# A change to a kernel

A Trainium2 kernel in raw Bass. Each change is traced through the code before it is run; then its result is given, and at the end why.

## The inputs

From the reference program:

~~~python
D_MODEL = 1024
BATCH = 1
SEQ = 1024
DEPTH = 2
DEC_BATCH = 8
DEC_SEQ = 1
PAST_LEN = 1024
PAGE_SIZE = 128
N_A_LAYERS = DEPTH // 2
N_B_LAYERS = DEPTH - N_A_LAYERS
D_RNN = D_MODEL
LRU_HEADS = 8
LRU_BLOCK = D_RNN // LRU_HEADS
LRU_CONV_W = 4
LRU_C = 8.0
N_HEADS = 16
HEAD_DIM = 64
N_KV_HEADS = 4
GROUP = N_HEADS // N_KV_HEADS
Q_WIDTH = N_HEADS * HEAD_DIM
L_CMP = 32
D_CMP = 16
CMP_HIDDEN = 128
L_SEL = 64
TOP_N = 8
WINDOW = 512
Q_BLOCK = 128
ROT_DIM = HEAD_DIM // 4
ROPE_THETA = 500000.0
N_KV_SLOTS = 4
D_FF = 3 * D_MODEL
FFN_CONV_W = 3
N_MOD = 6
EPS = 1e-6
NEG_INF = -1e30
FORCED_SCORE = 1e6
kernel_name = 'hawk_nsa_yoco_decode_step'
~~~

The reference program's inputs, by name, type and shape:

~~~text
x_prompt: float32 [1, 1024, 1024]
x_sample: float32 [8, 1, 1024]
c_prompt: float32 [1, 1024]
c_sample: float32 [8, 1024]
cache_nsa_kv: float32 [80, 128, 4, 4, 64]
page_table: int32 [8, 8]
state_nsa_win: float32 [8, 512, 2, 4, 64]
state_lru_h: float32 [1, 8, 1024]
state_lru_conv: float32 [1, 8, 3, 1024]
state_ffn_conv: float32 [2, 8, 2, 6144]
w_mod: float32 [2, 1024, 6144]
b_mod: float32 [2, 6144]
g_norm: float32 [2, 4, 1024]
w_lru_in: float32 [1, 1024, 2048]
b_lru_in: float32 [1, 2048]
w_lru_conv: float32 [1, 4, 1024]
b_lru_conv: float32 [1, 1024]
w_lru_gate: float32 [1, 2, 8, 128, 128]
b_lru_gate: float32 [1, 2, 1024]
lru_lambda: float32 [1, 1024]
w_lru_out: float32 [1, 1024, 1024]
g_kv: float32 [1024]
w_mod_kv: float32 [1024, 2048]
b_mod_kv: float32 [2048]
w_kv: float32 [1024, 1536]
pe_cmp: float32 [2, 32, 64]
w_cmp1: float32 [2, 2048, 128]
b_cmp1: float32 [2, 128]
w_cmp2: float32 [2, 128, 64]
w_nsa_qg: float32 [1, 1024, 1072]
w_nsa_out: float32 [1, 1024, 1024]
w_ffn_in: float32 [2, 1024, 6144]
w_ffn_conv: float32 [2, 3, 6144]
b_ffn_conv: float32 [2, 6144]
w_ffn_out: float32 [2, 3072, 1024]
~~~

## The kernel

This version passes the check below. Parts that the changes do not touch are left out, as marked.

~~~python
import numpy as np
import concourse.bass as bass
from concourse import mybir
F32 = mybir.dt.float32
F32R = mybir.dt.float32r
I32 = mybir.dt.int32
ALU = mybir.AluOpType
ACT = mybir.ActivationFunctionType
AXX = mybir.AxisListType.X
ds = bass.ds
P = 128
D = 1024
KT = D // P
# ... lines 14 to 16 left out
NCH = 3
CH = TOK // NCH
NC = 1 + NS
# ... lines 20 to 23 left out
PAIRS = 4
# ... lines 25 to 64 left out
def build(nc, a, o):
    base = 16512
    at = [base]
    def sb(name, shape, dt=F32, offset=None):
        size = 4 * int(np.prod(shape[1:]))
        if offset is None:
            offset = at[0]
            at[0] += (size + 31) // 32 * 32
        return nc.alloc_sbuf_tensor_at(name, shape, dt, offset=offset).ap()
# ... lines 74 to 78 left out
    w_raw = [sb(f"w_raw{i}", [P, 1024]) for i in range(2)]
    w_hi = [sb(f"w_hi{i}", [P, 1024], F32R) for i in range(2)]
    w_lo = [sb(f"w_lo{i}", [P, 1024], F32R) for i in range(2)]
    modT = sb("modT", [P, 112, NC])
    vec = sb("vec", [P, NV])
    spots = {"ident": at[0]}
    ident = sb("ident", [P, P])
    spots["rms"] = at[0]
    rms = sb("rms", [P, TOK])
    spots["cos"] = at[0]
    cosT = sb("cosT", [P, TOK])
    sinT = sb("sinT", [P, TOK])
    ts = sb("ts", [P, KT, NS])
    misc = sb("misc", [P, 8])
    deps, zero, one = misc[:, 0:1], misc[:, 1:2], misc[:, 2:3]
    ones = one.broadcast_to([P, P])
    mark, dmark, pmark = misc[0:1, 3:4], misc[0:1, 4:5], misc[0:1, 5:6]
    k_new = sb("k_new", [P, 2, 2, NS])
    spots["v_new"] = at[0]
    v_new = sb("v_new", [NS, 2, 256])
# ... lines 99 to 105 stand in the diff
    rst = sb("rst", [P, KT + 1], offset=spots["v_new"] + 1664)
    assert at[0] <= 229368, at[0]
    def view(name, region, shape, dt=F32, at_byte=0):
        assert at_byte + 4 * int(np.prod(shape[1:])) <= REG * 5
        return sb(name, shape, dt, offset=reg[region] + at_byte)
# ... lines 111 to 121 left out
    OS = [view("o_lo", 2, [P, KT, TOK], F32R), view("o_hi", 3, [P, KT, TOK], F32R)]
# ... lines 123 to 127 left out
    G = [view("g_hi", 1, [P, PAIRS, TOK], F32R), view("g_lo", 1, [P, PAIRS, TOK], F32R, REG // 2)]
# ... lines 129 to 142 left out
    def kvbuf(name, shape, dt, off):
        return view(name, 0, shape, dt, off)
    K2 = [kvbuf("k2_k", [P, 8, 4, 64], F32, 0), kvbuf("k2_v", [P, 8, 4, 64], F32, 8192)]
    KH = [kvbuf("k_sel", [P, 2, NPR], F32, 16384), kvbuf("k_win", [P, 2, NPR], F32, 24576)]
    VT = [kvbuf("v_sel", [P, QT, 256], F32, 49152), kvbuf("v_win", [P, QT, 256], F32, 57344)]
    kb = [kvbuf(f"kb{i}", [P, WIDE], F32, 33024 + 4192 * i) for i in range(2)]
    kx = kvbuf("kx", [P, WIDE], F32, 33024 + 2 * 4192)
    perm = kvbuf("perm", [P, P], F32, 65536)
    aw = [wbase]
    def awbuf(name, shape, dt=F32):
        ap = sb(name, shape, dt, offset=aw[0])
# ... lines 154 to 156 left out
    selm = awbuf("selm", [P, 4, QT, 16])
    gtok = awbuf("gtok", [P, QT, 48])
    gsmp = awbuf("gsmp", [NS, 48])
    wmask = awbuf("wmask", [P, 640])
# ... lines 161 to 167 stand in the diff
    RING = 32
    ring = [kvbuf(f"ring{h}", [P, RING * P], F32, 32768 * h) for h in range(2)]
    pbuf = [kvbuf(f"pbuf{i}", [P, NPR], F32, 4096 * i) for i in range(2)]
    C = pack([("w1k", [P, 16, P], F32), ("w1v", [P, 16, P], F32), ("w2", [P, 2, 64], F32), ("pe", [P, 64], F32),
# ... lines 172 to 174 left out
              ("cm", [P, 8], F32), ("cs", [P, 8], F32), ("ct", [P, 4, P], F32)], 3)
    C["b1c"] = misc[:, 6:8]
    OC = view("oc", 2, [P, KT, TOK])
# ... lines 178 to 205 left out
    sw1v = sb("sw1v", [P, 16, P], offset=aw0 + 16384)
    qpad = [qp0, qp1]
    shid = sb("shid", [P, 2, 4, 64], offset=aw0)
    s_w = sb("s_w", [P, 513], offset=aw0 + 3776 + 2 * 8192)
    PA = nc.alloc_psum_tensor("PA", [P, NCH, 512], F32).ap()
    PB = nc.alloc_psum_tensor("PB", [P, NCH, 512], F32).ap()
    both = nc.alloc_psum_tensor("PCD", [P, 2, 512], F32).ap()
    PC, PD = both[:, 0, :], both[:, 1, :]
    PS = [PA, PB]
    S = {}
    def sem(n):
        if n not in S:
            S[n] = nc.alloc_semaphore(n)
        return S[n]
# ... lines 220 to 224 left out
        return modT[:, PLACE[slot] * KT + c, 0:1]
    def mrows(slot):
        return modT[:, PLACE[slot] * KT:(PLACE[slot] + 1) * KT, :]
    def msamp(slot):
# ... lines 229 to 244 stand in the diff
        rows_of(pe, n * 16 + 16, PC)
        if p == 0 and isinstance(c, int) and c == 0:
            return
# ... lines 248 to 265 stand in the diff
        g = 64 if slot == 13 else (4 * (slot // 6) + {1: 0, 2: 1, 4: 2, 5: 3}[slot % 6]) * KT
        dve.scalar_tensor_tensor(m, m, 0.0 if slot % 6 in (2, 5) else 1.0, vb("g_norm", g, KT, NC), ALU.add, ALU.mult)
        dve.drain()
    def mod_load(sp, p, tiles=mt):
        after(sp, sem("md_rows"), p)
        t = p * 2 + FIRST
        src = a["mw"][t:t + 2] if isinstance(p, int) else a["mw"][ds(t, 2)]
        sp.dma_start(tiles, src.rearrange("t p n -> p t n")).then_inc(sem("mt_in"), 16)
# ... lines 274 to 280 left out
    def v(name, c):
        if isinstance(c, int):
            return vec[:, VC[name] + c:VC[name] + c + 1]
        return vec[:, ds(c + VC[name], 1)]
    def vb(name, c, n, inner):
        return vec[:, VC[name] + c:VC[name] + c + n].unsqueeze(2).broadcast_to([P, n, inner])
# ... lines 287 to 296 left out
    def square(act, n, k, src):
# ... lines 298 to 300 left out
        act.activation(c3(out) if src.ndim == 3 else out, src, ACT.Square).then_inc(sem("nsq_ready"), 1)
# ... lines 302 to 309 left out
    def stats(pe, n, evicted):
        warm(pe, PC, {1: 12, 3: 26, 5: 12, 7: 16}[n])
        pe.wait_ge(*evicted)
# ... lines 313 to 319 left out
        if n < 7:
            after(pe, sem("md_add"), 9 if n == 1 else 0)
# ... lines 322 to 335 left out
    def ffn_act(act, l):
        E0, D0, t0 = FFN_EV[l], FFN_DONE[l], (T_FFN0, T_FFN1)[l]
        act.wait_ge(sem("x_spill"), (64, 192)[l])
        def pair(c, p, mod):
            n = c * PAIRS + (p + FT * l)
            for b, u in enumerate(("ua", "ub")):
                if p == 0:
                    act.wait_ge(sem("tile_done"), c * 16 + (D0 + b + 1) - 8 * (0 if isinstance(c, int) and c == 0 else 1))
# ... lines 344 to 348 left out
                act.activation(c3(F[u][:, 2:2 + WIDE]), PS[(D0 + b) % 2][:, :, 0:CW], ACT.Copy).then_inc(sem("ev_act"), 1)
# ... lines 350 to 353 left out
        def first_sums():
            for n in range(KT):
                act.wait_ge(sem("tile_done"), D0 + 10 + n + 1)
                act.activation(c3(O0[:, n, :]), PS[(D0 + n) % 2][:, :, 0:CH], ACT.Copy).then_inc(sem("sum_out"), 1)
# ... lines 358 to 366 left out
    def ffn_dve(dve, l):
# ... lines 368 to 387 left out
        def conv(c, p, n, f):
            for b, (u, z) in enumerate(((F["ua"], F["za"]), (F["ub"], F["zb"]))):
# ... lines 390 to 393 left out
                if last:
# ... lines 395 to 399 left out
                    dve.tensor_tensor(u[:, 2 + 2 * CW:2 + TOK], ps[:, 2, 0:TOK - 2 * CW], rms[:, 2 * CW:TOK],
                                      ALU.mult).then_inc(sem("ev_act"), 1)
                    dve.drain()
                else:
                    dve.wait_ge(sem("ev_act"), (c * 8 + (FFN_EV[l] + 2 * p + b + 1)))
# ... lines 405 to 430 left out
        def last_gated(p, n, f):
            dve.wait_ge(sem("gelu_ready"), n + 1)
            for i in range(NCH):
                cs = slice(i * CH, (i + 1) * CH)
# ... lines 435 to 444 left out
                dve.tensor_tensor(G[1][:, p, cs], F["g32"][:, cs], G[0][:, p, cs].bitcast(F32),
                                  ALU.subtract).then_inc(sem("g_third" if i < NCH - 1 else "g_ready"), 1)
        def sums_out(c, first):
            for n in range(KT):
                dve.wait_ge(sem("tile_done"), c * 16 + (D0 + 10 + n + 1 if not (first == "last") else D0 + 8 + n + 1))
                ps = PS[(D0 + n) % 2][:, :, 0:CH]
                dst = c3(O0[:, n, :])
                dve.tensor_tensor(dst, dst, ps, ALU.add).then_inc(sem("sum_out"), 1)
# ... lines 453 to 456 left out
        def chunk(c):
            for p in range(PAIRS):
                n = c * PAIRS + (p + FT * l)
                f = c * PAIRS + p
                conv(c, p, n, f)
                if p == 0 and not (isinstance(c, int) and c < 2):
                    sums_out(c - 1, False)
                elif p == 0 and c == 1:
                    dve.wait_ge(sem("tile_done"), D0 + 10 + KT)
                if isinstance(c, int) and c == CHUNKS - 1 and p == PAIRS - 1:
                    last_gated(p, n, f)
# ... lines 468 to 474 stand in the diff
            chunk(c)
        chunk(CHUNKS - 1)
        if l == 0:
            prepare(dve, 5)
# ... lines 479 to 482 left out
    def ffn_pe(pe, tile, norm_tiles, l):
        t0 = (T_FFN0, T_FFN1)[l]
        E0, V0, D0 = FFN_EV[l], 48 * l, FFN_DONE[l]
        def products(ws, ps, acts, k, w0, first, last):
            whi, wlo = w_hi[ws], w_lo[ws]
            for n, (w, x) in enumerate(((whi, acts[0]), (whi, acts[1]), (wlo, acts[0]))):
                for c in range(NCH):
                    mm = pe.matmul(PS[ps][:, c, 0:CH], w[:, w0:w0 + P], x[:, k, c * CH:(c + 1) * CH],
                                   start=(first and n == 0), stop=(last and n == 2))
            return mm
        def up(c, p, w, ws=None):
            for b in range(2):
                pe.wait_ge(sem("w_split"), w + b + 1)
                if p == 1 and not (isinstance(c, int) and c == 0):
                    pe.wait_ge(sem("sum_out"), c * 8 + (V0 + b - 1))
                else:
                    pe.wait_ge(sem("ev_act"), c * 8 + (E0 + 2 * p + b - 1))
                tile(None, ws if ws and b == 0 else (t0 + b) % 2, (D0 + b) % 2, HB, width=CW)
        def down(c, w, last_chunk=False):
            if last_chunk:
                pe.wait_ge(sem("w_split"), w + 1)
                pe.wait_ge(sem("g_ready"), c * PAIRS + (3 + FT * l))
                for b in range(2):
                    pe.wait_ge(sem("ev_act"), c * 8 + (E0 + b + 7))
# ... lines 507 to 510 left out
                for i in range(NCH):
                    if i < NCH - 1:
                        pe.wait_ge(sem("g_third"), 2 * l + i + 1)
                    else:
                        pe.wait_ge(sem("g_ready"), c * PAIRS + (4 + FT * l))
# ... lines 516 to 521 left out
            else:
                pe.wait_ge(sem("g_ready"), c * PAIRS + (PAIRS + FT * l))
            for d in range(1 if last_chunk else 0, 4):
                pe.wait_ge(sem("w_split"), w + d + 1)
                for b in range(2):
                    if d == 0:
                        pe.wait_ge(sem("ev_act"), c * 8 + (E0 + b + 9))
                    else:
                        pe.wait_ge(sem("sum_out"), c * 8 + (V0 + 2 * d + b - 1))
                    tile(None, (t0 + d) % 2, (D0 + b) % 2, G, K=PAIRS, kw=256, off=b * P)
        for p in range(PAIRS):
# ... lines 533 to 540 left out
        def chunk(c, mod):
# ... lines 542 to 546 left out
            for p in range(1, PAIRS):
                up(c, p, w + 4 + 2 * p)
                if mod:
                    ffn_mod(pe, c, p)
# ... lines 551 to 557 stand in the diff
    VAL = (6, 7, 10, 11)
    KV_EV, KV_DONE = 72, 120
    def aux_uses():
        use, at_use = {}, 0
# ... lines 562 to 567 left out
    PCD = [PC, PD]
    def kv_act(act):
# ... lines 570 to 575 left out
        for n in range(12):
# ... lines 577 to 584 left out
            act.activation(c3(kb[n % 2]), PS[n % 2][:, :, 0:CW], ACT.Copy).then_inc(sem("ev_act"), 1)
# ... lines 586 to 595 left out
    def kv_pe(pe, tile, norm_tiles, first_tiles):
# ... lines 597 to 613 left out
        for n in range(2, 12):
            pe.wait_ge(sem("w_split"), T_KV + n + 1)
            pe.wait_ge(sem("ev_act"), KV_EV + n - 1)
# ... lines 617 to 625 left out
    def kv_dve(dve):
        dve.tensor_copy(csil2, csil)
        dve.tensor_copy(fold2, fold).then_inc(sem("csil_kept"), 1)
        dve.drain()
        dve.wait_ge(sem("rms_out"), 2)
        def scaled(n):
            k = kb[n % 2]
            dve.wait_ge(sem("ev_act"), KV_EV + n + 1)
# ... lines 634 to 638 left out
        def used(n):
            kind, t = n // 2, n % 2
            if kind < 2:
                for half in range(2):
                    for par in range(2):
                        src = kb[n % 2][half * 64:half * 64 + 64, 0:NPR].rearrange("p (n m two) -> p m n two", m=8, two=2)
                        cp = dve.tensor_copy(K2[kind][par * 64:par * 64 + 64, :, 2 * t + half, :], src[:, :, :, par])
                cp.then_inc(sem("kb_used"), 1)
            elif n in ROT:
# ... lines 648 to 651 left out
                for c in range(3):
                    u = USE[n] + c
                    dve.wait_ge(sem("aux_done"), u + 1)
                    cs = slice(c * CH, (c + 1) * CH)
                    dve.tensor_tensor(kx[:, cs], PCD[u % 2][:, 0:CH], sinT[:, cs], ALU.mult).then_inc(sem("aux_used"), 1)
# ... lines 657 to 662 left out
            else:
# ... lines 664 to 671 left out
                dve.tensor_copy(v_new[0:NS, b, t * P:(t + 1) * P], PCD[u % 2][0:NS, 0:P]).then_inc(sem("aux_used"), 1)
# ... lines 673 to 724 left out
    def norm_act(act, n, x_done, scale):
# ... lines 726 to 735 left out
        act.activation(rms[:, NPR:TOK], PD[:, 0:NS], ACT.Sqrt, bias=deps).then_inc(sem("sqrt_done"), 1)
        act.wait_ge(sem("rms_spread2"), n // 2)
        act.activation(rms[:, 0:512], PC, ACT.Copy)
        act.activation(rms[:, 512:1024], PD, ACT.Copy).then_inc(sem("rms_out"), 1)
    Q_EV, Q_DONE = 84, 132
    def q_pe(pe, tile):
        for n in range(2, 9):
            pe.wait_ge(sem("w_split"), T_Q + n + 1)
            pe.wait_ge(sem("ev_act"), Q_EV + n - 1)
            tile(None, n % 2, n % 2, HB, width=CW, freed="q_free" if n == 8 else None)
    def gates_pe(pe):
# ... lines 747 to 749 left out
        pe.transpose(PD[0:NS, 0:48], rms[0:48, NPR:TOK], ident[0:48, 0:48]).then_inc(sem("gt_done"), 1)
    def q_rows(n):
        return XQ[:, n * TOK:n * TOK + WIDE] if n < 8 else kx
    def q_act(act):
        act.wait_ge(sem("x_spill"), 128)
        for n in range(9):
            act.wait_ge(sem("tile_done"), Q_DONE + n + 1)
            after(act, sem("q_scaled"), n)
            act.activation(c3(q_rows(n)), PS[n % 2][:, :, 0:CW], ACT.Copy).then_inc(sem("ev_act"), 1)
# ... lines 759 to 763 left out
        act.activation(flat(C["ct"])[:, 0:2 * P], PC[:, 0:2 * P], ACT.Copy).then_inc(sem("cmp_hidden"), 1)
    def q_dve(dve):
        for n in range(9):
            q = q_rows(n)
            dve.wait_ge(sem("ev_act"), Q_EV + n + 1)
# ... lines 769 to 780 left out
        dve.tensor_tensor(C["b1c"], PD[:, 64:66], vec[:, VC["b_cmp1"]:VC["b_cmp1"] + 2], ALU.add).then_inc(sem("cmp_ready"), 1)
        dve.wait_ge(sem("gt_done"), 1)
        dve.tensor_scalar(flat(gtok), PC[:, 0:QT * 48], 0.5, 0.5, ALU.mult, ALU.add)
        dve.tensor_scalar(gsmp, PD[0:NS, 0:48], 0.5, 0.5, ALU.mult, ALU.add).then_inc(sem("gates_ready"), 1)
# ... lines 785 to 798 left out
    def stage_c_pe(pe):
# ... lines 800 to 807 left out
        pe.wait_ge(sem("ev_act"), Q_EV + 8)
        compress_pe(pe, 0, 0, 16).then_inc(sem("cmp_mm"), 1)
        pe.wait_ge(sem("cmp_hidden"), 1)
        for kv in range(2):
            mm = pe.matmul(PD[:, 64 + kv:65 + kv], flat(C["ct"])[:, kv * P:(kv + 1) * P], fold2[:, 0:1], start=True, stop=True,
                           skip_group_check=True)
# ... lines 814 to 817 left out
        pe.wait_ge(sem("ev_act"), Q_EV + 9)
# ... lines 819 to 838 left out
        for half in range(2):
            for t in range(2):
                mm = pe.matmul(PB[64 * half:64 * half + 63, 2, t * 64:(t + 1) * 64], C["hid"][:, 1, 2 * t + half, 0:63],
                               C["w2"][:, 1, :], start=True, stop=True, skip_group_check=True)
        mm.then_inc(sem("cmp_mm"), 1)
        for u in range(16):
# ... lines 845 to 853 left out
            for r in range(4):
                mm = pe.transpose(PB[:, u % 2, r * P:(r + 1) * P], pbuf[u % 2][:, 512 + r * P:512 + (r + 1) * P], ident)
            mm.then_inc(sem("ctr_done"), 1)
            pe.wait_ge(sem("md_ev"), 32 + u)
            rows_of(pe, 16 * (u // 2 + 1), PA[:, 2, :], csil2, mt2[u % 2], f"mt2_in{u % 2}")
# ... lines 859 to 871 stand in the diff
        act.wait_ge(sem("cmp_ready"), 1)
        act.activation(C["hid"][:, 0, :, 0:63], hidden(PB[:, 0, :]), ACT.Gelu_apprx_tanh,
                       bias=C["b1c"][:, 0:1]).then_inc(sem("cmp_hidden"), 1)
        act.wait_ge(sem("cmp_mm"), 5)
        act.activation(C["hid"][:, 1, :, 0:63], hidden(PB[:, 1, :]), ACT.Gelu_apprx_tanh,
                       bias=C["b1c"][:, 1:2]).then_inc(sem("cmp_hidden"), 1)
# ... lines 878 to 883 left out
        for u in range(16):
# ... lines 885 to 889 left out
            act.activation(flat(C["ct"]), PB[:, u % 2, :], ACT.Copy).then_inc(sem("ct_ready"), 1)
            row_out(act, 32 + u, PA[:, 2, :], mr2)
            act.wait_ge(sem("oc_mm"), u + 1)
            act.activation(OC[:, t * 4:t * 4 + 4, i * P:(i + 1) * P], PCD[u % 2].rearrange("p (r n) -> p r n", n=P),
                           ACT.Copy).then_inc(sem("oc_done"), 1)
# ... lines 895 to 900 left out
    def select_blocks(dve, im, out, top, im2, n, rows=P):
# ... lines 902 to 927 left out
    def stage_c_dve(dve):
# ... lines 929 to 960 left out
        for u in range(16):
# ... lines 962 to 971 left out
            dve.tensor_reduce(C["cs"], s3, AXX, ALU.add)
# ... lines 973 to 976 left out
                dve.tensor_scalar(C["cs"], C["cs"], 1e-30, None, ALU.max)
# ... lines 978 to 982 left out
            dve.tensor_tensor(s3, s3, bn(C["cs"], i), ALU.mult).then_inc(sem("pc_done"), 1)
# ... lines 984 to 986 left out
            if u == 0:
                dve.wait_ge(sem("cmp_mm"), 6)
                for half in range(2):
                    vs = slice(64 * half, 64 * half + 63)
                    cp = dve.tensor_copy(C["vc"][vs, :, 64 * half:64 * half + 64],
                                         PB[vs, 2, 0:128].rearrange("p (t n) -> p t n", n=64))
# ... lines 993 to 1009 left out
                rotate_dve(dve, u - 1, 1)
            if u in (3, 7, 11):
                rank_four(dve, t, i - 3)
# ... lines 1013 to 1022 stand in the diff
        if step == 0:
            dve.wait_ge(sem("qpk_in"), 16 * (4 + 2 * t))
            dve.tensor_tensor(qpk, qpk, cosT, ALU.mult)
# ... lines 1026 to 1039 left out
    def tables_in(sp):
        sp.wait_ge(sem("kb_rotated"), 4)
        for dst, src in ((cosT, a["cos_packed"]), (sinT, a["sin_packed"])):
            sp.dma_start(dst, src).then_inc(sem("qpk_in"), 16)
    def pack_in(sp, t):
# ... lines 1045 to 1051 left out
        for i, dst in enumerate((qpk, qsw)):
            sp.dma_start(dst, q_dram[i][t * P:(t + 1) * P]).then_inc(sem("qpk_in"), 16)
# ... lines 1054 to 1068 left out
    GROUPS, LAST_GROUP, FIRST_GROUP, UNIT_END, SLOT, EVICTED = [], [], [], [], [], []
# ... lines 1070 to 1091 left out
    def runs(g, split_diagonal):
        j, tiles = GROUPS[g]
# ... lines 1094 to 1101 left out
    def att_pe(pe):
# ... lines 1103 to 1105 left out
        pe.wait_ge(sem("md_add"), 18)
# ... lines 1107 to 1118 left out
        def transposes(g):
            j, tiles = GROUPS[g]
            pe.wait_ge(sem("p_ready"), 2 * (2 * j + tiles[-1][0]) + 2)
# ... lines 1122 to 1129 left out
        def values(g):
            j, tiles = GROUPS[g]
# ... lines 1132 to 1153 left out
    def att_act(act):
        def copy_out(g):
# ... lines 1156 to 1158 left out
            act.activation(to, of, ACT.Copy).then_inc(sem("pt_ready"), 1)
# ... lines 1160 to 1173 left out
    def att_dve(dve):
        def maxima(g):
            j, tiles = GROUPS[g]
# ... lines 1177 to 1195 left out
        def add(j):
            r, t, i = BLOCKS[j]
            dve.wait_ge(sem("pv_done"), LAST_GROUP[j] + 1)
            dst = OC[:, r + 4 * t, i * P:(i + 1) * P]
            dve.tensor_tensor(dst, dst, PS[j % 2][:, 2, 0:P], ALU.add).then_inc(sem("oc_added"), 1)
# ... lines 1201 to 1216 left out
    def stage_c_pool(pool):
        for u in range(16):
# ... lines 1219 to 1226 left out
            pool.tensor_tensor(blocks(pb[:, 512:1024], i), blocks(pb[:, 0:512], i),
                               gtok[:, i, t * 8:t * 8 + 8].unsqueeze(2).broadcast_to([P, 8, seen(i)]), ALU.mult).then_inc(sem("pg_ready"), 1)
# ... lines 1229 to 1244 left out
    def new_rows(pe, s, b, out, rhs_of):
        q = s // 2
        for t in range(2):
            mm = pe.matmul(out, qpad[b][:, s, t, :], rhs_of(t), start=(s % 2 == 0 and t == 0), stop=(s % 2 == 1 and t == 1),
                           skip_group_check=True)
# ... lines 1250 to 1252 left out
    def smp_pe(pe):
        pe.wait_ge(sem("oc_added"), 64)
        pe.wait_ge(sem("smp_in"), 16 * 7)
        def rows(bank, c0, n, s):
# ... lines 1257 to 1264 left out
        for s in range(NS + 1):
            if s < NS:
# ... lines 1267 to 1271 left out
                for kv in range(2):
                    for m in range(16):
                        rhs = big[:, :, kv * 256 + (m % 8) * 32:kv * 256 + (m % 8) * 32 + 32].rearrange("p j (g b) -> p j g b", b=8)
                        dst = out[kv][:, :, 1:65] if m < 8 else out[kv][:, :, 0:64]
# ... lines 1276 to 1280 left out
            if s >= 1:
# ... lines 1282 to 1287 left out
                for g in range(4):
                    mm = pe.matmul(PD[0:63, g * 64:(g + 1) * 64], shid[:, 1, g, 0:63], sw2[:, 1, :], start=True, stop=True,
                                   skip_group_check=True)
# ... lines 1291 to 1303 left out
        pe.matmul(PD[:, 256:304], sE, gsmp, start=True, stop=True, skip_group_check=True).then_inc(sem("sgate_mm"), 1)
        pe.wait_ge(sem("pc_ready"), 1)
        pe.matmul(PA[:, 2, 256:320], perm, s_c, start=True, stop=True, skip_group_check=True).then_inc(sem("simp_mm"), 1)
# ... lines 1307 to 1309 left out
        pe.transpose(PB[0:NS, 1, P:2 * P], pnew[:, 1, :], ident).then_inc(sem("sT_done"), 1)
        pe.wait_ge(sem("sp_ready"), 2)
        pe.transpose(PD[0:64, 0:P], s_c, ident).then_inc(sem("sT_done"), 1)
# ... lines 1313 to 1327 left out
        pe.transpose(PB[0:NS, 1, 0:P], pnew[:, 0, :], ident).then_inc(sem("sT_done"), 1)
# ... lines 1329 to 1336 left out
        value_rows(0, lambda cs: pnT[:, 0, cs], lambda s: v_new[0:NS, 0, :], False, True).then_inc(sem("so_mm"), 1)
    def out_first(pe):
# ... lines 1339 to 1345 left out
        pe.wait_ge(sem("ev_act"), 92)
# ... lines 1347 to 1359 left out
    def smp_act(act):
        def keys_out(q):
            act.wait_ge(sem("page_used"), 2 * q + 2)
            for c in range(2):
                p = 32 * turned(q, c)
                act.activation(s_s[32 * q:32 * q + 32, c * 512:(c + 1) * 512], PA[p:p + 32, c, :], ACT.Copy).then_inc(sem("keys_out"), 1)
        for s in range(NS):
# ... lines 1367 to 1369 left out
            for kv in range(2):
                gl = act.activation(shid[:, kv, :, 0:63], hidden(PB[:, 1 + kv, :]), ACT.Gelu_apprx_tanh,
                                    bias=C["b1c"][:, kv:kv + 1])
# ... lines 1373 to 1376 left out
        for n, (buf, w) in enumerate(((s_c, 63), (s_w, 513), (s_s, 1025))):
            if n == 2:
                act.wait_ge(sem("sT_done"), 1)
                act.activation(pT[:, 8:12, :].rearrange("p k n -> p (k n)"), PC, ACT.Copy)
                act.activation(pnT[:, 1, :], PB[0:NS, 1, P:2 * P], ACT.Copy).then_inc(sem("pT_early"), 1)
                act.wait_ge(sem("sT_done"), 2)
                act.activation(pT[0:64, 12, :], PD[0:64, 0:P], ACT.Copy).then_inc(sem("pT_early"), 1)
# ... lines 1384 to 1387 left out
        act.activation(pT[:, 0:4, :].rearrange("p k n -> p (k n)"), PA[:, 0, :], ACT.Copy).then_inc(sem("pT_half"), 1)
        act.wait_ge(sem("vwin_used"), 1)
        for k in range(KT):
            act.activation(OS[1][:, k, 0:NPR], OC[:, k, 0:NPR], ACT.Copy).then_inc(sem("o_hi"), 1)
        act.wait_ge(sem("so_copied"), 1)
        act.activation(OS[1][:, :, NPR:TOK], OC[:, :, NPR:TOK], ACT.Copy).then_inc(sem("o_hi"), 1)
    def smp_dve(dve):
# ... lines 1395 to 1407 left out
        for s in range(NS):
            dve.wait_ge(sem("skc_done"), s + 1)
            dve.tensor_copy(kcs, PC[:, 0:126].rearrange("p (t n) -> p t n", n=63))
            dve.tensor_copy(vcs[0:63, s, :], PD[0:63, 0:256]).then_inc(sem("skc_ready"), 1)
# ... lines 1412 to 1469 left out
        def low(k, cols):
            src = OC[:, :, cols] if k is None else OC[:, k, cols]
            hi = OS[1][:, :, cols] if k is None else OS[1][:, k, cols]
            dst = OS[0][:, :, cols] if k is None else OS[0][:, k, cols]
            dve.tensor_tensor(dst, src, hi.bitcast(F32), ALU.subtract).then_inc(sem("o_ready"), 1)
# ... lines 1475 to 1478 left out
        dve.tensor_copy(s_w[:, 0:512].rearrange("p (a n) -> p a n", n=256), PB[:, 0:3:2, 0:256]).then_inc(sem("so_rows"), 1)
# ... lines 1480 to 1484 left out
        for t in range(2):
            for half in range(2):
                hs = slice(64 * half, 64 * half + 64)
                for par in range(2):
                    x0 = 48 * par + 8 * t + 4 * half
                    dst = OC[hs, 4 * t:4 * t + 4, NPR + par:TOK:2].rearrange("p r (a s) -> p a s r", a=2)
# ... lines 1491 to 1496 left out
    def smp_sp(sp):
# ... lines 1498 to 1502 left out
        for dst, n in ((sw1k, "w1k"), (sw1v, "w1v"), (sw2, "w2"), (perm, "rowsum"), (sE, "rows"), (s_hm, "head_of_row"), (s_smp, "sample_of_row")):
            sp.dma_start(flat(dst), a[n]).then_inc(sem("smp_in"), 16)
        sp.wait_ge(sem("ptab_in"), 16)
        def pages(s, src, dst, name, first=0, last=PAGES):
            for j in range(first, last):
                page = sp.value_load(ptab[0:1, s * PAGES + j:s * PAGES + j + 1], min_val=0, max_val=NPHYS - 1)
                sp.dma_start(dst(j), a[src][ds(page, 1)].rearrange("o p n -> (o p) n")).then_inc(sem(name), 16)
# ... lines 1510 to 1530 left out
    def _(sp):
        for dst, src in ((cT, a["cT"]), (vec, a["vec"]), (fold, a["fold"]), (ident, a["ident"])):
            sp.dma_start(dst, src).then_inc(sem("const_in"), 16)
# ... lines 1534 to 1538 left out
        def tile_load(t, b):
            after(sp, sem("w_split"), t - 1)
            src = a["w"][t] if isinstance(t, int) else a["w"][ds(t, 1)].rearrange("o p n -> (o p) n")
            sp.dma_start(w_raw[b], src).then_inc(sem(f"w_in{b}"), 16)
# ... lines 1543 to 1555 left out
        def gate_weights(j):
            after(sp, sem("gate_mm"), j * 3)
            src = a["gw"][j] if isinstance(j, int) else a["gw"][ds(j, 1)].rearrange("o p n -> (o p) n")
            sp.dma_start(L["gw"], src).then_inc(sem("gw_in"), 16)
# ... lines 1560 to 1614 left out
        sp.wait_ge(sem("md_fold"), 32)
        for dst, src in ((cosT, a["cos"]), (sinT, a["sin"])):
            sp.dma_start(dst, src).then_inc(sem("rope_in"), 16)
# ... lines 1618 to 1633 left out
        for dst, n in ((C["cadd"], "cadd"), (C["cmul"], "cmul"), (C["m1"], "m1"), (C["m2"], "m2"), (wmask, "wmask")):
            sp.dma_start(flat(dst), a[n]).then_inc(sem("att_in"), 16)
# ... lines 1636 to 1704 left out
    def _(act):
# ... lines 1706 to 1709 left out
        def squares(n, src, ready):
            b = NB[NREG[n]]
            for k in range(KT):
# ... lines 1713 to 1716 left out
                act.activation(b[f"sq{k % 2}_{NREG[n]}"], src[:, k, :], ACT.Square).then_inc(sem("sq_ready"), 1)
            act.wait_ge(sem("sq_used"), 4 * n + 8)
            act.activation(c3(rms), PA[:, :, 0:CH], ACT.Sqrt, bias=deps).then_inc(sem("sqrt_done"), 1)
        def root(n):
            act.wait_ge(sem("col_sums"), n // 2 + 1)
            act.activation(rst, PA[:, 0, 0:KT + 1], ACT.Sqrt, bias=deps).then_inc(sem("sqrt_done"), 1)
            if n < 7:
                for half in range(2):
                    act.wait_ge(sem("rms_spread"), n + half)
                    act.activation(rms[:, half * 512:half * 512 + 512], PCD[half], ACT.Copy).then_inc(sem("row_out"), 1)
# ... lines 1727 to 1737 left out
        for b in range(4):
            act.wait_ge(sem("mod_mm"), b + 1)
            act.activation(mrow[:, b, :], PB[:, b, :] if b < 3 else PC, ACT.Copy).then_inc(sem("mod_row"), 1)
        act.wait_ge(sem("prep_done"), 1)
        modulate(0, HA, 1, 0)
        def lru_gates(j):
            act.activation(mark, deps[0:1, :], ACT.Tanh)
            row_out(act, j, PD)
            for c in range(NCH):
# ... lines 1747 to 1750 left out
                cs = slice(c * CH, (c + 1) * CH)
# ... lines 1752 to 1761 left out
            act.activation(L["lq"], L["lq"], ACT.Identity, bias=lhalf, scale=0.5).then_inc(sem("t3_ready"), 1)
# ... lines 1763 to 1765 left out
        def lru_tail():
            j = KT - 1
            row_out(act, j, PD)
            for c in range(NCH):
# ... lines 1770 to 1772 left out
                cs = slice(c * CH, (c + 1) * CH)
# ... lines 1774 to 1782 left out
                act.activation(L["lq"][:, cs], L["lq"][:, cs], ACT.Identity, bias=lhalf, scale=0.5).then_inc(sem("t3_ready"), 1)
            act.wait_ge(sem("root_used"), j)
            for c in range(NCH):
                cs = slice(c * CH, (c + 1) * CH)
                act.activation(rms[:, cs], L["tr"][:, cs], ACT.Sqrt).then_inc(sem("root_ready"), 1)
        def lru_y(j):
# ... lines 1789 to 1791 left out
            act.activation(c3(kslice(Y, j)), PA[:, :, 0:CH], ACT.Gelu_apprx_tanh, bias=v("b_lru_in", j)).then_inc(sem("ev_act"), 1)
        def lru_u(j):
# ... lines 1794 to 1796 left out
            act.activation(c3(L["lu"][:, 3:3 + TOK]), PB[:, :, 0:CH], ACT.Identity,
                           bias=v("b_lru_in", j + 8)).then_inc(sem("ev_act"), 1)
# ... lines 1799 to 1816 left out
        act.activation(WX[1][0], w_raw[0], ACT.Copy).then_inc(sem("wx_hi"), 1)
        row_out(act, 8, PC)
        for n in range(KT):
            act.wait_ge(sem("tile_done"), 16 + n + 1)
            square(act, 1, n, PS[n % 2][:, :, 0:CH])
            act.activation(c3(O1[:, n, :]), PS[n % 2][:, :, 0:CH], ACT.Copy).then_inc(sem("ev_act"), 1)
# ... lines 1823 to 1839 left out
        for n in range(KT):
            act.wait_ge(sem("tile_done"), 141 + n + 1)
            square(act, 5, n, PS[n % 2][:, :, 0:CH])
            act.activation(c3(O1[:, n, :]), PS[n % 2][:, :, 0:CH], ACT.Copy).then_inc(sem("ev_act"), 1)
# ... lines 1844 to 1851 left out
    def _(pe):
# ... lines 1853 to 1877 left out
        for b in range(4):
            pe.wait_ge(sem(f"mw_in{b}"), 16)
            bank = PB[:, b, :] if b < 3 else PC
# ... lines 1881 to 1891 left out
        def norm_tiles(t, p0, hn, evicted, n):
            r = NREG[n]
            root = NB[r][f"t0_{r}"]
            for b in range(2):
                pe.wait_ge(sem("w_split"), t + b + 1)
                after(pe, sem("ev_act"), evicted + b)
# ... lines 1898 to 1920 left out
            pe.matmul(PD[:, 0:NS], ones, rms[:, NPR:TOK], start=True, stop=True).then_inc(sem("part_sums"), 1)
# ... lines 1922 to 1934 left out
        def first_tiles(t, p0, hn, evicted, between):
# ... lines 1936 to 1943 left out
            after(pe, sem("ev_act"), evicted)
# ... lines 1945 to 1951 left out
            after(pe, sem("ev_act"), evicted + 1)
# ... lines 1953 to 1958 left out
                    if b == 0:
                        pe.wait_ge(sem("h_ready"), 8 * hn + k + 1)
                    mm = terms(b, k, ((w_hi, HB[1]),), range(NCH), False, k == KT - 1)
                mm.then_inc(sem("tile_done"), 1)
# ... lines 1963 to 1977 stand in the diff
                pe.wait_ge(sem("md_ev"), j + 1)
            pe.matmul(PD[:, 0:CH], L["gw"][:, P:2 * P], x, start=True, stop=True).then_inc(sem("gate_mm"), 1)
        def lru_pair(j):
# ... lines 1981 to 1988 stand in the diff
        lru_pair(0)
        lru_pair(1)
# ... lines 1991 to 1996 stand in the diff
                    mm = pe.matmul(PS[n][:, c, 0:CH], w[:, k * P:(k + 1) * P], x[:, k, c * CH:(c + 1) * CH],
                                   start=(k == 0 and i == 0), stop=(k == KT - 1 and i == 2))
            return mm
        pe.wait_ge(sem("w_split"), T_LRUO + 1)
        pe.wait_ge(sem("ev_act"), 2 * KT)
# ... lines 2002 to 2007 left out
        pe.wait_ge(sem("md_add"), 7)
        for c in range(NCH):
            x = L["uc"][:, c * CH:(c + 1) * CH]
            pe.matmul(GB[c][0], L["gw"][:, 0:P], x, start=True, stop=True)
            if c == 0:
                pe.wait_ge(sem("md_ev"), KT)
            if c == 2:
                pe.wait_ge(sem("gate_ev"), 3 * KT - 2)
            pe.matmul(GB[c][1], L["gw"][:, P:2 * P], x, start=True, stop=True).then_inc(sem("gate_mm"), 1)
# ... lines 2017 to 2023 stand in the diff
        rows_of(pe, 16 * 9, PC)
        for c in range(NCH):
            pe.wait_ge(sem("s_ready"), KT + c)
# ... lines 2027 to 2030 left out
        def out_rest(pe):
            for n in range(1, KT):
                pe.wait_ge(sem("w_split"), T_O + n + 1)
                pe.wait_ge(sem("ev_act"), 93 + n - 1)
                tile(None, (T_O + n) % 2, n % 2, [OS[1], OS[0]])
        for n in range(2, KT):
            pe.wait_ge(sem("w_split"), T_LRUO + n + 1)
            pe.wait_ge(sem("ev_act"), 16 + n - 1)
            tile(None, WX[1] if n == 2 else n % 2, n % 2, SS)
            if n == 2:
                pe.wait_ge(sem("md_add"), 8)
            if n < 5:
# ... lines 2043 to 2049 stand in the diff
        kv_pe(pe, tile, norm_tiles, first_tiles)
        q_pe(pe, tile)
        stage_c_pe(pe)
        att_pe(pe)
# ... lines 2054 to 2056 left out
        stats(pe, 5, (sem("ev_act"), 101))
# ... lines 2058 to 2060 left out
    def _(dve):
# ... lines 2062 to 2100 left out
        def normed_samples(src, r=rms[:, NPR:TOK]):
            dve.tensor_tensor(ts, src[:, :, NPR:TOK], r.unsqueeze(1).broadcast_to([P, KT, NS]), ALU.mult)
            dve.drain()
        def modulate(n, src, dst, scale, shift):
# ... lines 2105 to 2119 left out
            for k in range(KT + 1):
# ... lines 2121 to 2125 left out
                if k >= 1:
                    dve.wait_ge(sem("hi_done"), k)
                    dve.tensor_tensor(dst[1][:, k - 1, 0:NPR], b[f"h{(k - 1) % 2}_{NREG[n]}"][:, 0:NPR],
                                      dst[0][:, k - 1, 0:NPR].bitcast(F32), ALU.subtract).then_inc(sem("h_ready"), 1)
            dve.drain()
        def residual(r, n, src, gate, scale=None, shift=None):
# ... lines 2132 to 2139 left out
            rows = rms[:, 0:NPR] if n < 7 else flat(PB[:, 0:2, :])
# ... lines 2141 to 2198 left out
        def lru_decay(j):
            tr, ti, q, am, uc = (L[n] for n in ("tr", "ti", "lq", "am", "uc"))
            dve.wait_ge(sem("gate_ev"), j * 3 + 3)
            dve.scalar_tensor_tensor(ti, ti, 1.0, uc, ALU.add, ALU.mult).then_inc(sem("u_used"), 1)
            dve.wait_ge(sem("t3_ready"), j + 1)
            dve.scalar_tensor_tensor(am, tr, 1.0, q, ALU.add, ALU.mult)
            dve.drain()
            dve.scalar_tensor_tensor(q, am, 2.0, q, ALU.subtract, ALU.mult)
            dve.drain()
            dve.scalar_tensor_tensor(am, tr, 1.0, q, ALU.subtract, ALU.mult)
            dve.scalar_tensor_tensor(q, ti, -1.0, q, ALU.mult, ALU.mult).then_inc(sem("ti_used"), 1)
            dve.drain()
# ... lines 2211 to 2227 left out
        def lru_tail():
            j = KT - 1
            tr, ti, q, am, uc, hs = (L[n] for n in ("tr", "ti", "lq", "am", "uc", "hs"))
            for c in range(NCH):
                cs = slice(c * CH, (c + 1) * CH)
# ... lines 2233 to 2242 left out
            for c in range(NCH):
                cs = slice(c * CH, (c + 1) * CH)
                ps = slice(c * CH, min((c + 1) * CH, NPR))
                dve.wait_ge(sem("root_ready"), j + c + 1)
                dve.tensor_tensor(q[:, cs], q[:, cs], rms[:, cs], ALU.mult)
# ... lines 2248 to 2250 left out
                dve.tensor_tensor_scan(hs[:, ps], am[:, ps], q[:, ps], hs[:, c * CH - 1:c * CH] if c else 0.0, ALU.mult, ALU.add)
# ... lines 2252 to 2257 left out
                dve.tensor_tensor(y[:, cs], hs[:, cs], y[:, cs], ALU.mult)
                dve.drain()
                dve.tensor_copy(SS[0][:, j, cs], y[:, cs])
                dve.drain()
                dve.tensor_tensor(SS[1][:, j, cs], y[:, cs], SS[0][:, j, cs].bitcast(F32),
                                  ALU.subtract).then_inc(sem("s_ready"), 1)
            dve.wait_ge(sem("w_split"), T_LRUO + 2)
# ... lines 2265 to 2271 stand in the diff
        lru_state(0)
        with dve.Fori(2, KT - 1) as j:
            add_bias(dve, j * 2 - 4, 2, pair, j - 1)
            lru_decay(j - 1)
            lru_conv(j)
            lru_state(j - 1)
# ... lines 2278 to 2291 stand in the diff
        residual(0, 1, O1, 2, 4, 3)
        lo_rows(dve, 1, 2, 4)
        ffn_dve(dve, 0)
        residual(1, 3, O0, 5, 13, 12)
# ... lines 2296 to 2312 left out
def _ffn_tiles(w_in, w_out):
# ... lines 2314 to 2318 left out
    tiles = []
# ... lines 2320 to 2364 left out
def _layout(I):
# ... lines 2366 to 2383 left out
    tiles = []
# ... lines 2385 to 2449 left out
~~~

## The check

Each version is built for the chip and then run in the instruction-level simulator with its race detector on. The run must end, and the outputs must be finite and agree with the reference within bounds. A version can fail by a data race, a semaphore race, a deadlock, NaN or inf, wrong values, a read of memory that it has not written, or a refusal by the build. The simulator fills memory that was never written with NaN and refuses most reads of bytes that still belong to an earlier tile. The race detector takes semaphore waits and drains, with what follows from them, as order. Queue order serves between TensorE's matmuls and transposes, except in the row-tile case below; on another engine it does not order a compute instruction's write after an earlier compute instruction's read, whatever the distance. It also counts as data races, when nothing orders them, two engines on one PSUM bank and 32-partition quadrant, reads included; two matmuls from different row tiles of one tiling mode into one bank and quadrant; and two Pool instructions in which different Q7 cores both read or both write the same 16 partitions, the cores being counted from each operand's start partition. A wait on an engine's compute instruction covers its earlier compute instructions. Most reads of SBUF or PSUM bytes last written under another tensor's name are refused, padding included.

## Change 1, to the kernel above

~~~diff
--- before.py
+++ after.py
@@ -99,7 +99,7 @@
     csil = sb("csil", [P, 96], offset=spots["v_new"])
     fold = sb("fold", [P, NC], offset=spots["v_new"] + 384)
     mt = sb("mt", [P, 2, TOK], offset=spots["cos"])[:, :, 0:NPR]
-    mr = sb("mr", [P, 2, P], offset=spots["v_new"] + 512)
+    mr = sb("mr", [P, P], offset=spots["v_new"] + 512)
     sp2 = sb("sp2", [P, KT], offset=spots["v_new"] + 1536)
     sp2n = sb("sp2n", [P, KT], offset=spots["v_new"] + 1568)
     lhalf = sb("lhalf", [P, 1], offset=spots["v_new"] + 1600)
@@ -161,7 +161,7 @@
     pt = [awbuf(f"pt{i}", [P, 2, 512]) for i in range(2)]
     mt2 = [view("mt2_even", 3, [P, 2, NPR]), view("mt2_odd", 3, [P, 2, NPR], F32, 8192)]
     qpk, qsw = kvbuf("qpk", [P, TOK], F32, 33024), kvbuf("qsw", [P, TOK], F32, 33024 + 4192)
-    mr2 = kvbuf("mr2", [P, 2, P], F32, 41376)
+    mr2 = kvbuf("mr2", [P, P], F32, 41376)
     csil2, fold2 = kvbuf("csil2", [P, 96], F32, 46016), kvbuf("fold2", [P, NC], F32, 46400)
     nmx, psm = awbuf("nmx", [P, 16, 2]), awbuf("psm", [P, 16, 2])
     q_keep = view("q_keep", 3, [P, 4, NS], F32, 33024)
@@ -229,16 +229,16 @@
         return modT[:, PLACE[slot] * KT:(PLACE[slot] + 1) * KT, 1:NC]
     def rows_of(pe, landed, bank, cs=csil, tiles=mt, loaded="mt_in"):
         pe.wait_ge(sem(loaded), landed)
-        for k in range(KT):
-            q = 32 * (k % 4)
-            mm = pe.matmul(bank[q:q + 32, 0:2 * P].rearrange("p (e n) -> p e n", n=P), cs[:, NC * k:NC * k + 32],
-                           tiles[:, :, k * P:(k + 1) * P], start=(k < 4), stop=(k >= 4), skip_group_check=True)
+        for k in range(KT // 2):
+            for e in range(2):
+                for h in range(2):
+                    q, kk = 64 * e + 32 * h, 4 * h + k
+                    mm = pe.matmul(bank[q:q + 32, 0:P], cs[:, NC * kk:NC * kk + 32], tiles[:, e, kk * P:(kk + 1) * P],
+                                   start=(k == 0), stop=(k == KT // 2 - 1), skip_group_check=True)
         mm.then_inc(sem("md_rows"), 1)
-    def fold_of(pe, evicted, out, rows=mr, f=fold):
+    def fold_of(pe, evicted, out, rows=mr):
         pe.wait_ge(sem("md_ev"), evicted)
-        for e in range(2):
-            mm = pe.matmul(out[:, e * NC:(e + 1) * NC], rows[:, e, :], f, start=True, stop=True, skip_group_check=True)
-        mm.then_inc(sem("md_fold"), 1)
+        pe.transpose(out, rows, ident).then_inc(sem("md_fold"), 1)
     def ffn_mod(pe, c, p):
         n = c * PAIRS + (p + 12)
         pe.wait_ge(sem("md_ev"), n)
@@ -248,18 +248,20 @@
         if p == 1:
             pe.wait_ge(sem("md_add"), c + 9)
         q = (p - 1) % PAIRS
-        fold_of(pe, n, PD[:, 2 * q * NC:2 * (q + 1) * NC])
+        fold_of(pe, n, PD[:, q * P:(q + 1) * P])
     def row_out(act, p, bank, rows=mr):
         act.wait_ge(sem("md_rows"), p + 1)
         after(act, sem("md_fold"), p)
-        act.activation(rows, bank[:, 0:2 * P].rearrange("p (e n) -> p e n", n=P), ACT.Copy).then_inc(sem("md_ev"), 1)
+        act.activation(rows, bank[:, 0:P], ACT.Copy).then_inc(sem("md_ev"), 1)
     def add_bias(dve, d0, n, src, folded):
         t = d0 + FIRST
         dst = modT[:, t:t + n, :] if isinstance(d0, int) else modT[:, ds(t, n), :]
         bias = vec[:, t:t + n] if isinstance(d0, int) else vec[:, ds(t, n)]
+        part = src.rearrange("p (t h c) -> p t h c", h=2, c=32)
         dve.wait_ge(sem("md_fold"), folded)
-        dve.tensor_tensor(dst, src.rearrange("p (q c) -> p q c", c=NC), bias.unsqueeze(2).broadcast_to([P, n, NC]),
-                          ALU.add).then_inc(sem("md_add"), 1)
+        dve.tensor_tensor(dst, part[:, :, 0, 0:NC], bias.unsqueeze(2).broadcast_to([P, n, NC]), ALU.add)
+        dve.drain()
+        dve.tensor_tensor(dst, dst, part[:, :, 1, 0:NC], ALU.add).then_inc(sem("md_add"), 1)
     def prepare(dve, slot):
         dve.drain()
         m = modT[:, PLACE[slot] * KT:(PLACE[slot] + 1) * KT, :]
@@ -468,7 +470,7 @@
                 else:
                     gated(c, p, n)
                 if p == 0 and l == 0 and not (isinstance(c, int) and c == 0):
-                    add_bias(dve, c * 8 + 16, 8, PD[:, 0:8 * NC], c * PAIRS + 12)
+                    add_bias(dve, c * 8 + 16, 8, PD, c * PAIRS + 12)
         chunk(0)
         chunk(1)
         with dve.Fori(2, CHUNKS - 1) as c:
@@ -551,7 +553,7 @@
         for c in range(1, CHUNKS - 1):
             chunk(c, l == 0)
         if l == 0:
-            fold_of(pe, 32, PD[:, 6 * NC:8 * NC])
+            fold_of(pe, 32, PD[:, 3 * P:4 * P])
         chunk(CHUNKS - 1, False)
         down(CHUNKS - 1, t0 + 68, True)
     ROT = (4, 5, 8, 9)
@@ -859,13 +861,13 @@
             if u >= 1:
                 if u % 4 == 1:
                     pe.wait_ge(sem("md_add"), 14 + u // 4)
-                n = 2 * ((u - 1) % 4) * NC
-                fold_of(pe, 32 + u, PB[:, 2, n:n + 2 * NC], mr2, fold2)
+                n = (u - 1) % 4 * P
+                fold_of(pe, 32 + u, PB[:, 2, n:n + P], mr2)
             pe.wait_ge(sem("ct_ready"), u + 1)
             if u == 0:
                 pe.wait_ge(sem("cmp_ready"), 3)
             pe.matmul(PCD[u % 2], C["vc"][:, t, :], flat(C["ct"]), start=True, stop=True).then_inc(sem("oc_mm"), 1)
-        fold_of(pe, 48, PB[:, 2, 6 * NC:8 * NC], mr2, fold2)
+        fold_of(pe, 48, PB[:, 2, 3 * P:4 * P], mr2)
     def stage_c_act(act):
         act.activation(mark, deps[0:1, :], ACT.Gelu_apprx_tanh)
         act.wait_ge(sem("cmp_mm"), 2)
@@ -1013,10 +1015,10 @@
             if u % 4 < 2 and u >= 4:
                 drop_four(dve, (u - 4) // QT, (u - 4) % QT // 4 * 4, u % 4)
             if u >= 4 and u % 4 == 0:
-                add_bias(dve, 56 + 2 * u, 8, PB[:, 2, 0:8 * NC], 32 + u)
+                add_bias(dve, 56 + 2 * u, 8, PB[:, 2, :], 32 + u)
                 if u != 8:
                     prepare(dve, 7 + u // 4)
-        add_bias(dve, 88, 8, PB[:, 2, 0:8 * NC], 48)
+        add_bias(dve, 88, 8, PB[:, 2, :], 48)
         prepare(dve, 11)
         dve.drain()
     def rotate_dve(dve, step, t):
@@ -1963,15 +1965,14 @@
         def lru_mod(j):
             after(pe, sem("gate_ev"), j * 3)
             rows_of(pe, j * 16 + 16, PD)
-            if not isinstance(j, int) or j > 0:
-                pe.wait_ge(sem("ev_act"), j * 2 + 2)
-                fold_of(pe, j, PB[:, 2, CH:CH + 2 * NC])
         def gate_chunk(j, c):
             if c == 0:
                 lru_mod(j)
             pe.wait_ge(sem("uc_ready"), j + 1)
             pe.wait_ge(sem("gw_in"), (j + 1) * 16)
             after(pe, sem("gate_ev"), j * 3 + c)
+            if c == 0 and not (isinstance(j, int) and j == 0):
+                fold_of(pe, j, PC[:, CH:CH + P])
             x = L["uc"][:, c * CH:(c + 1) * CH]
             pe.matmul(PC[:, 0:CH], L["gw"][:, 0:P], x, start=True, stop=True)
             if c == 0:
@@ -1981,8 +1982,6 @@
             for b in range(2):
                 pe.wait_ge(sem("w_split"), j * 2 + b + 1)
                 after(pe, sem("ev_act"), j * 2 + b - 1)
-                if b and (not isinstance(j, int) or j > 1):
-                    pe.wait_ge(sem("md_add"), j - 1)
                 first = isinstance(j, int) and j == 0
                 tile(None, b, b, HA, h0=0 if first and b == 0 else None,
                      between=None if first or b else lambda c: gate_chunk(j - 1, c))
@@ -1991,6 +1990,8 @@
         with pe.Fori(2, KT) as j:
             lru_pair(j)
         lru_mod(KT - 1)
+        pe.wait_ge(sem("ev_act"), 2 * KT)
+        fold_of(pe, KT - 1, PB[:, 2, CH:CH + P])
         def out_terms(n, k, thirds=range(NCH)):
             for i, (w, x) in enumerate(((w_hi[n], SS[0]), (w_hi[n], SS[1]), (w_lo[n], SS[0]))):
                 for c in thirds:
@@ -2017,7 +2018,7 @@
         pe.wait_ge(sem("s_ready"), 7)
         out_terms(0, 6)
         pe.wait_ge(sem("gate_ev"), 3 * KT)
-        fold_of(pe, 8, PD[:, P:P + 2 * NC])
+        fold_of(pe, 8, PD[:, P:2 * P])
         pe.wait_ge(sem("w_split"), T_LRUO + 2)
         for k in range(7):
             out_terms(1, k)
@@ -2043,7 +2044,7 @@
                 pe.wait_ge(sem("md_ev"), 8 + n - 1)
                 rows_of(pe, 16 * (9 + n - 1), PC)
             if n < 6:
-                fold_of(pe, 8 + n - 1, PD[:, 2 * (n - 2) * NC:2 * (n - 1) * NC])
+                fold_of(pe, 8 + n - 1, PD[:, (n - 2) * P:(n - 1) * P])
         stats(pe, 1, (sem("ev_act"), 24))
         ffn_pe(pe, tile, norm_tiles, 0)
         stats(pe, 3, (sem("sum_out"), CHUNKS * 8))
@@ -2265,7 +2266,7 @@
             dve.wait_ge(sem("wx_hi"), 1)
             dve.tensor_tensor(WX[1][1], w_raw[0], WX[1][0].bitcast(F32), ALU.subtract).then_inc(sem("w_split"), 1)
             dve.drain()
-        pair = PB[:, 2, CH:CH + 2 * NC]
+        pair = PC[:, CH:CH + P]
         lru_conv(0)
         lru_decay(0)
         lru_conv(1)
@@ -2278,14 +2279,14 @@
         add_bias(dve, 10, 2, pair, 6)
         lru_decay(KT - 2)
         lru_state(KT - 2)
-        add_bias(dve, 12, 2, pair, 7)
+        add_bias(dve, 12, 2, PB[:, 2, CH:CH + P], 7)
         lru_conv(KT - 1)
         lru_tail()
-        add_bias(dve, 14, 2, PD[:, P:P + 2 * NC], 8)
+        add_bias(dve, 14, 2, PD[:, P:2 * P], 8)
         prepare(dve, 2)
         for k in range(1, 6):
             acc_add(dve, 1, k)
-        add_bias(dve, 16, 8, PD[:, 0:8 * NC], 12)
+        add_bias(dve, 16, 8, PD, 12)
         prepare(dve, 4)
         for k in range(6, KT):
             acc_add(dve, 1, k)
~~~

### Trace

1. Hunks in order.
   - 99, 161: `mr` and `mr2` shrink from [P,2,P] to [P,P].
   - 229: `rows_of` now writes 64e+32h quadrants, 128 columns. `fold_of` becomes a `pe.transpose` through `ident` and loses argument `f`.
   - 248: the `ffn_mod` fold goes to `PD[:, q*P:(q+1)*P]`. `row_out` copies [P,128]. `add_bias` becomes two adds with a drain between.
   - 468, 551: the FFN `add_bias` takes all of PD, and the last FFN fold goes to `PD[:, 3P:4P]`.
   - 859, 1013: stage C folds go to PB bank 2, 128 columns each, and the bias reads the whole bank.
   - 1963: the LRU fold moves from PB bank 2 in `lru_mod` to `PC[:, CH:CH+P]` in `gate_chunk` at c=0. `wait_ge(ev_act, j*2+2)` goes with it.
   - 1981: `wait_ge(md_add, j-1)` is removed from `lru_pair`.
   - 1991: fold 7 is placed after the loop, in PB bank 2.
   - 2017, 2043: folds into PD, 128 columns each.
   - 2265, 2278: `pair` becomes `PC[:, CH:CH+P]`, bias 7 reads PB, later ones read PD.

2. Arithmetic of `rows_of`. KT fixes 8 chunks. For e=0, h=0 quadrant 0 sums kk=0..3; h=1 quadrant 32 sums kk=4..7; e=1 takes 64 and 96. Each quadrant has its own start at k=0 and stop at k=3. The Trainium skill (PSUM) states that `first_mm` clears bits only over the bank and the quadrants written, so the four interleaved groups do not disturb each other. With NC = 9 (1 + 8 samples) the widest slice is 63:95 of the 96-wide `csil`, the same extent as before.

3. Do the transposed columns match `add_bias`? Transposed column = 64e+32h+c. `"p (t h c)"` with h=2, c=32 splits 128 as t=2 and 512 as t=8, matching n=2 and n=8. Columns 0:NC of h=0 and h=1 are added, giving all eight chunks. The second add reads `dst` after `dve.drain()`, and each add has only one PSUM input. `md_add` is raised on the second, so its count per call is still one.

4. Is the transpose operand available? `ident` is [P,P] F32, loaded on `const_in` beside `fold`, which the old fold read. Stage C and the sample part still transpose with it afterwards. Whether PE's early waits cover `const_in` lies in left-out lines, so nothing is rested on it. An fp32 transpose into fp32 PSUM keeps its dtype.

5. Widths: TOK = 1032 gives CH = 344; `PC[:, 344:472]` and `PB[:, 2, 344:472]` fit 512. `PD[:, 3P:4P]` ends at 512. `mr` and `mr2` shrink inside their old bytes.

6. Deadlock around the moved fold? For j=1: `lru_mod(1)` issues `rows_of`; ACT's `row_out(1)` waits `md_fold` 1. PE then waits `uc_ready` 2 and `gw_in` 32, folds with `md_ev` 1 (raised by `row_out(0)`), and only later waits `md_ev` 2 before the PD gate matmul. So fold 1 is issued before anything that needs it. For j=7, `lru_mod(7)` is followed by `ev_act` 16 and fold 7, ahead of the later `md_ev` 8. The chain moves.

7. What orders the DVE read of the new PC columns against PE's next PC write? On PE, trip j=1, c=0:
   `fold_of(pe, j, PC[:, CH:CH + P])`, raising `md_fold` to 1, and directly after `pe.matmul(PC[:, 0:CH], L["gw"][:, 0:P], x, ...)`. No wait stands between them.
   On DVE, loop trip j=2: `add_bias(dve, j * 2 - 4, 2, pair, j - 1)` waits `md_fold` 1 and reads `PC[:, 344:472]`, partitions 0..127. Both touch bank PC in every quadrant, at disjoint columns. A matmul write against a VectorE read there counts as a race, since collisions go by bank and quadrant, as the Trainium skill (PSUM) says.

8. Could another wait order them? PE to DVE: the matmul comes after the increment the DVE waits on, so `md_fold` does not cover it. `lru_decay(1)`, which waits `gate_ev` 6, stands after `add_bias` in that loop. The preceding `lru_state(0)` has left-out waits; the natural one is the root of step 0. The tail's `act.activation(rms[:, cs], L["tr"][:, cs], ACT.Sqrt)` shows roots being read from the single `tr`, which the gates of step 1 overwrite, so that root belongs before gates 1 on ACT and cannot vouch for the step 1 matmul.
   DVE to PE: the matmul would need `md_add` 1. The old `md_add` wait in `lru_pair` is removed, and `after(pe, gate_ev, 3)` and `uc_ready` 2 (from `lru_conv(1)`, before this `add_bias`) are older events. Neither direction closes.

9. ACT as a third party: after that matmul raises its step's gate, ACT evicts PC's gate values while the DVE may still read PC; no `md_add` wait on ACT is printed. A middle trip is the same: PE's fold 4 is followed by the gate 4 matmul, and the DVE's bias 4 waits only `md_fold` 4. In the old code the fold lay in PB bank 2, after `ev_act`, and the next PB tile waited `md_add`; that pairing is gone.

10. Is the fold 4 to fold 5 overwrite ordered? Fold 5 waits `uc_ready` 6 from `lru_conv(5)`, which follows bias 4 on the DVE and its later drains, so that reuse closes. The last one, fold 7 in PB, is followed by `pe.wait_ge(sem("md_add"), 7)` before the tail gates.

11. Remaining places. Stage C: fold at u=1 overwrites `PB[:, 2, 0:128]`, where the DVE read `vc`; PE passed `cmp_ready` 3 at u=0, which appears to cover that copy. Group reuse waits `md_add` 14 + u//4 at u%4==1. In the FFN, p==1 waits `md_add` c+9 before PD is refilled. The output tiles wait `md_add` 8 at n==2 before PD is rewritten. These hold on the printed lines.

12. Forecast: values and shapes are consistent and no cycle is found, but the LRU loop leaves PE's gate matmul into PC unordered with the DVE's bias read of the same bank. It is met from step 1 on, independent of timing under a detector that follows waits. A data race should be reported first.

Verdict before the run: it fails with a data race (chance of passing: 7 in 100).

### Result

The version failed with a data race.

~~~text
PsumBankConflict: PSUM bank conflict (core 0): DVE READ(PCD) and the earlier Activation READ(PCD) both use PSUM bank 6, partitions 0-31, and nothing orders them: the earlier instruction is Activation instruction #63 and engine DVE is only synchronized with Activation instructions through #56.
Prior Instruction I-4187 : ACT Activation out=[dt.float32@tr_130_set+344:[[1032, 128], [1, 344]]] in=[dt.float32@PCD_set:[[1024, 128], [1, 344]], dt.float32@vec_56_set:R[Activation_tmp_4173][[650, 128], [1, 1]], 0.5, 0] func=ActivationFunctionType.Tanh 
Current Instruction I-27258 : DVE TensorTensor out=[dt.float32@modT_55_set:R[DVE_tmp_27271][[1008, 128], [1, 18]]] in=[dt.float32@PCD_set+344:[[1024, 128], [64, 2], [1, 9]], dt.float32@vec_56_set:R[DVE_tmp_27265][[650, 128], [1, 2], [0, 9]]] op=AluOpType.add 
~~~

## Trying a fix

Steps 7 to 9 found it; step 9 names this pair. The DVE TensorTensor at PCD+344 is `add_bias` on `pair`; Activation #63 is the gate Tanh on PCD, beyond the synchronized #56. The `PC` gate matmul must wait for that bias's `md_add` after the fold.

~~~diff
--- before.py
+++ after.py
@@ -1974,4 +1974,5 @@
             if c == 0 and not (isinstance(j, int) and j == 0):
                 fold_of(pe, j, PC[:, CH:CH + P])
+                pe.wait_ge(sem("md_add"), j)
             x = L["uc"][:, c * CH:(c + 1) * CH]
             pe.matmul(PC[:, 0:CH], L["gw"][:, 0:P], x, start=True, stop=True)
~~~

Bias j raises `md_add` to j, so the gate matmul into `PC`, and the Tanh behind it, follow the DVE read; earlier Tanh reads precede the fold through `gate_ev` 3j. The new risk is a deadlock: bias j stands behind `lru_state(j - 1)`, whose root likely precedes gates j on ACT, as `tr` is reused. The counts match for j from 1 to 6. A hidden second fault remains possible, but passing is likelier. Chance of passing: 80 in 100.

The patched version passed the check.

The pass confirms that the `md_add` wait closes the race and makes no deadlock, within the simulator; the patched version was not run on a chip. It is a cure: PE holds the gate matmul, and so the Tanh, until the bias has read. Given up is part of the removal of `md_add` waits. "must wait" is too strong, since order on the DVE side would also serve. That roots precede gates was a guess at left-out lines. That the Tanh waits for `gate_mm`, and that ACT raises `gate_ev` after its Tanh reads, also rests on left-out lines.

## Why change 1 failed

The deciding rule is per bank and quadrant, reads included, from the message and the Trainium skill's PSUM page. That page measured ScalarE and VectorE reads colliding even at disjoint columns, with mostly wrong data, so a chip could raise the error and return wrong data where the two overlap. Before the change, `ev_act` ahead of the fold and `md_add` ahead of the next PB tile protected the read.

The trace in hindsight. Steps 7 to 9 decided it. Step 7 found the missing order, using PE's gate matmul as the partner; step 9 named the reported partner, "ACT evicts PC's gate values while the DVE may still read PC". The message is silent on the PE pair.

Step 9 slips in a detail: the matmul into PC raises nothing, and `gate_mm` is raised by the matmul into PD that follows it in the same chunk; its point stands.

Step 8 guessed at the left-out waits of `lru_state(0)`, and the message settles that doubt for this pair: what the DVE had waited for by then did not reach the Tanh. Step 4 left the `const_in` wait open. The patched version's pass leaves no checker fault over `ident`, or over step 11's places, in the simulator.

To carry over. When a change moves a small PSUM result into spare columns of a bank that other engines use, check that its reader is ordered against every other engine's access to that bank and quadrant, and not only against the producer. Reads by ACT and DVE count, even at disjoint columns.
